# One hybrid block step: pooling, LRU, convolution branches, gates and MLP

A Trainium2 kernel in Tile, and a series of changes to it. Each change is traced through the code, then its result is given.

The kernel carries 264 tokens (256 prompt, 8 sample) through one block, with 16 feature tiles of 128 partitions. Weight chunks of up to 1024 columns stream from `wall` into six `raw` slots (the first half of chunk 0 comes from `first_in`); `split` turns each into a high and a low part in `whi` and `wlo`, three steps ahead of use, and TensorE adds three products per tile into PSUM tiles of tag `acc`. The chunk loop counts steps in `now`; `later` and the stage queues place the vector, scalar and GpSimd work of the branches between the matmuls of successive chunks. No semaphore is written by hand: the tracked read and write dependencies on tiles, and the release of slots within a tag, order the engines and the transfers.

## The inputs

The reference program's inputs, by name, type and shape:

~~~text
x_prompt: float32 [1, 256, 2048]
x_sample: float32 [8, 1, 2048]
state_pool: float32 [1, 8, 15, 512]
state_lru_conv: float32 [1, 8, 3, 1024]
state_lru_h: float32 [1, 8, 1024]
state_conf_conv: float32 [1, 8, 30, 512]
g_mix: float32 [1, 2048]
w_in: float32 [1, 2048, 3584]
w_pool_grp: float32 [1, 4, 128, 128]
pool_scale: float32 [1, 512]
w_pool_br: float32 [1, 512, 2048]
w_lru_conv: float32 [1, 4, 1024]
b_lru_conv: float32 [1, 1024]
w_lru_a: float32 [1, 8, 128, 128]
b_lru_a: float32 [1, 1024]
w_lru_x: float32 [1, 8, 128, 128]
b_lru_x: float32 [1, 1024]
lru_lambda: float32 [1, 1024]
w_lru_br: float32 [1, 1024, 2048]
w_conf_conv: float32 [1, 31, 512]
b_conf_conv: float32 [1, 512]
g_conf: float32 [1, 512]
b_conf: float32 [1, 512]
w_conf_br: float32 [1, 512, 2048]
w_gate: float32 [1, 2048, 6144]
b_gate: float32 [1, 6144]
w_out: float32 [1, 2048, 2048]
g_mlp: float32 [1, 2048]
w_up: float32 [1, 2048, 8192]
w_down: float32 [1, 8192, 2048]
g_final: float32 [2048]
~~~

## The kernel

This version passes the check below.

~~~python
from contextlib import ExitStack
import numpy as np
import concourse.bass as bass
import concourse.tile as tile
from concourse import mybir
from concourse._compat import with_exitstack
F32 = mybir.dt.float32
F32R = mybir.dt.float32r
AF = mybir.ActivationFunctionType
ALU = mybir.AluOpType
AX = mybir.AxisListType
P = 128
D = 2048
TP = 256
TS = 8
N = TP + TS
KD = D // P
EPS = 1e-6
LN_EXP = "natural_log_exp_and_others"
ROOT = "abs_reciprocal_sqrt_and_small"
GELU_C = 1.5957691216057308
GELU_K = 0.044715
_PARAMS = [("pool_scale", 4), ("w_lru_conv", 32), ("b_lru_conv", 8), ("b_lru_a", 8),
           ("b_lru_x", 8), ("lru_lambda", 8), ("w_conf_conv", 124), ("b_conf_conv", 4), ("g_conf", 4),
           ("b_conf", 4), ("b_gate", 48), ("g_mlp", 16), ("g_final", 16), ("count", 16)]
PCOL, _at = {}, 0
for _n, _c in _PARAMS:
    PCOL[_n] = (_at, _at + _c)
    _at += _c
NPAR = _at
S_POOL, S_LC, S_CC, S_H = 0, 512, 768, 1760
S_IN = 1824
O_POOL, O_LC, O_CC, O_H = 1824, 1884, 1908, 2028
S_OUT = 2036
CH = 1024
NRAW = 6
NHI = 4
LRU_AT = ((4, 1), (4, 3), (4, 5), (4, 6))
WARM = 11
DUAL = 4
AHEAD = 3
X_AT = {0: (4,), 1: (5,), 2: (6, 7), 3: (8, 9), 4: (10, 11), 5: (12, 13), 6: (14, 15)}
def weight_plan():
    groups = [("w_in", 0, 16, m) for m in (1, 2, 0, 3, 4, 6, 5)]
    for g in range(4):
        groups += [("w_gate", 0, 16, t) for t in ((0, 4, 1), (5,), (2, 6), (3, 7))[g]]
        groups += [("w_pool_br", 0, 4, g), ("w_lru_br", 0, 8, g)]
    for g in range(4):
        groups += [("w_gate", 0, 16, 8 + g)]
        groups += [("w_conf_br", 0, 4, m) for m in ((), (), (0, 1), (2, 3))[g]]
    groups += [("w_out", 0, 16, m) for m in range(4)]
    for q in range(4):
        groups += [("w_up", 0, 16, q * 4 + m) for m in range(4)]
        groups += [("w_down", q * 16, 16, m) for m in range(4)]
    chunks = [("dual", 0, k, CH) for k in range(DUAL)]
    for gi, (name, _, k, m) in enumerate(groups):
        for c in range(DUAL // 2 if gi < 2 else 0, k // 2):
            chunks.append(("dense", gi, c, CH))
            if name == "w_in" and (m, c) in LRU_AT:
                chunks.append(("lru", LRU_AT.index((m, c)), 0, 512))
            if (name, m) == ("w_gate", 0) and c == 3:
                chunks += [("grp", 0, 0, 512), ("none", 0, 0, 0)]
    return groups, chunks
@with_exitstack
def hybrid_step(ctx: ExitStack, tc: tile.TileContext, first_in, x_in, par_in, st_in, wall, y_out, st_out):
    nc = tc.nc
    cpool = ctx.enter_context(tc.tile_pool(name="cpool", bufs=1))
    psum = ctx.enter_context(tc.tile_pool(name="psum", bufs=8, space=bass.MemoryType.PSUM))
    ctx.enter_context(tc.manual_schedule())
    def f(ap):
        return ap.bitcast(F32)
    raw = cpool.tile([P, NRAW, CH], F32, name="raw")
    whi = cpool.tile([P, NHI, CH], F32R, name="whi")
    wlo = cpool.tile([P, NHI, CH], F32R, name="wlo")
    qtmp = cpool.tile([P, 16 * N], F32, name="qtmp", tag="Q")
    GX = cpool.tile([P, KD + KD * N], F32, name="GX")
    X = GX[:, KD:].rearrange("p (k n) -> p k n", k=KD)
    A = cpool.tile([P, 32, N], F32R, name="A")
    B = [cpool.tile([P, 8, N], F32, name=f"tmp{i}", tag=f"B{i}") for i in range(4)]
    sums = cpool.tile([P, 16, N], F32R, name="sums", tag="L")
    G = cpool.tile([P, 24, N], F32, name="G")
    par = cpool.tile([P, NPAR], F32, name="par")
    st = cpool.tile([P, S_OUT], F32, name="st")
    rstd = cpool.tile([P, N], F32, name="rstd")
    ones = cpool.tile([P, P], F32, name="ones")
    ones_r = cpool.tile([P, P], F32R, name="ones_r")
    eps = cpool.tile([P, 1], F32, name="eps")
    sp = cpool.tile([P, 16], F32, name="sp")
    gfin = cpool.tile([P, KD], F32, name="gfin")
    def pv(name, i=None, n=1):
        a, b = PCOL[name]
        return par[:, a:b] if i is None else par[:, a + i:a + i + n]
    def acc():
        return psum.tile([P, 512], F32, name="acc", tag="acc")
    Gf = G.rearrange("p a n -> p (a n)")
    pext = qtmp[:, 2900:2900 + 4 * (15 + TP)].rearrange("p (g n) -> p g n", g=4)
    vext = B[3].rearrange("p a n -> p (a n)")[:, 8 * N - 4 * (30 + TP):].rearrange("p (g n) -> p g n", g=4)
    done = set()
    groups, chunks = weight_plan()
    n_pairs = len(chunks) // 2
    def dma_pair(p):
        s = (2 * p) % NRAW
        if p >= n_pairs:
            return
        if chunks[2 * p][3] == chunks[2 * p + 1][3] == CH:
            nc.sync.dma_start(raw[:, s:s + 2, :], wall[p].rearrange("p (a c) -> p a c", a=2))
        else:
            for h in range(2):
                if chunks[2 * p + h][3]:
                    dma_part(2 * p + h, 0, chunks[2 * p + h][3])
    def dma_part(c, a, b):
        nc.sync.dma_start(raw[:, c % NRAW, a:b], wall[c // 2, :, c % 2 * CH + a:c % 2 * CH + b])
    def dma_x(a, b, eng=nc.sync):
        a, b = KD * (a > 0) + a * N, KD + b * N
        eng.dma_start(GX[:, a:b], x_in[:, a:b])
    head = raw[:, NRAW - 1, :]
    HX, HW = KD, KD + N
    def split(j, s=None):
        if j >= len(chunks) or not chunks[j][3]:
            return
        r, h, lo = raw[:, j % NRAW, :], whi[:, j % NHI, :], wlo[:, j % NHI, :]
        if s is None:
            s = slice(0, chunks[j][3])
        elif s.stop <= 512:
            r = head[:, HW:HW + 512]
        nc.scalar.copy(h[:, s], r[:, s])
        nc.vector.tensor_tensor(lo[:, s], r[:, s], f(h[:, s]), op=ALU.subtract)
    def sent(x):
        return x.rearrange("p (t j) -> p j t", t=2)
    def halves(x):
        return x.rearrange("p (t j) -> p t j", t=2)
    def res(ps):
        return ps[:, :N].rearrange("p (j t) -> p t j", t=2)
    def spread(prompt, sample, ps, f):
        r, h = res(ps), N // 2
        for d, a, t in ((prompt[:, :h], r[:, 0, :], slice(0, h)), (prompt[:, h:], r[:, 1, :TP - h], slice(h, TP)),
                        (sample, r[:, 1, TP - h:], slice(TP, N))):
            nc.vector.tensor_tensor(d, a, f[:, t], op=ALU.mult)
    def mm3(ps, whi_t, wlo_t, xh, xl, first, last):
        xh, xl = sent(xh), sent(xl)
        nc.tensor.matmul(ps[:, :N], whi_t, xh, start=first, stop=False)
        nc.tensor.matmul(ps[:, :N], whi_t, xl, start=False, stop=False)
        nc.tensor.matmul(ps[:, :N], wlo_t, xh, start=False, stop=last)
    queues = {"lru": [], "pool": [], "conf": []}
    ready_at = dict.fromkeys(queues, 0)
    credit = {"act": 0.0, "dve": 0.0, "pool": 0.0}
    income = {"act": 1.6, "dve": 1.4, "pool": 2.4}
    now = [0]
    delayed = []
    def stage(q, eng, cost, fns, gap=1):
        queues[q].append([eng, cost, list(fns), gap])
    def need(q, flag):
        queues[q].append(flag)
    def mark(q, flag):
        stage(q, "none", 0.0, [lambda: done.add(flag)], 0)
    def later(n, fn):
        delayed.append((now[0] + n, fn))
    def run_bg():
        if "lru" in done:
            income.update(act=1.3, dve=1.0)
        for item in [d for d in delayed if d[0] <= now[0]]:
            delayed.remove(item)
            item[1]()
        for e in credit:
            credit[e] = min(credit[e], 0.5 * income[e]) + income[e]
        for q, todo in queues.items():
            while todo and ready_at[q] <= now[0]:
                if isinstance(todo[0], str):
                    if todo[0] not in done:
                        break
                    todo.pop(0)
                    continue
                eng, cost, fns, gap = todo[0]
                if eng != "none" and credit[eng] < min(cost, income[eng]):
                    break
                fns.pop(0)()
                if eng != "none":
                    credit[eng] -= cost
                if not fns:
                    todo.pop(0)
                    ready_at[q] = now[0] + gap
    def spend(**kw):
        for e, c in kw.items():
            credit[e] -= c
    def root_seed(dst, ps, scale, load=True):
        if load:
            nc.scalar.preload_act_table_set(LN_EXP)
        nc.scalar.activation(dst, ps, AF.Ln, bias=eps, scale=scale)
        nc.scalar.activation(dst, dst, AF.Exp, scale=-0.5)
    def inverse_root(dst, ps, scale, t):
        root_seed(dst, ps, scale)
        nc.vector.tensor_tensor(t, dst, dst, op=ALU.mult)
        nc.vector.scalar_tensor_tensor(t, ps, EPS / scale, t, op0=ALU.add, op1=ALU.mult)
        nc.vector.tensor_scalar(t, t, -0.5 * scale, 1.5, op0=ALU.mult, op1=ALU.add)
        nc.vector.tensor_tensor(dst, dst, t, op=ALU.mult)
    def rms_close(total, hi, lo, wait=1):
        split_plain(hi, lo, total)
        spend(dve=0.35, act=0.4)
        def close():
            ps = total_mm(hi, lo)
            inverse_root(rstd, ps[:, :N], 1.0, G[:, 9, :])
            spend(dve=1.4, act=0.8)
        later(wait, close)
    def total_mm(hi, lo):
        ps = acc()
        nc.tensor.matmul(ps[:, :N], ones_r, hi, start=True, stop=False)
        nc.tensor.matmul(ps[:, :N], ones_r, lo, start=False, stop=True)
        return ps
    def split_scaled(hi, lo, x, g, dve=False):
        if dve:
            nc.vector.tensor_scalar(hi, x, g, None, op0=ALU.mult)
        else:
            nc.scalar.activation(hi, x, AF.Copy, scale=g)
        nc.vector.scalar_tensor_tensor(lo, x, g, f(hi), op0=ALU.mult, op1=ALU.subtract)
    def split_plain(hi, lo, x):
        nc.scalar.copy(hi, x)
        nc.vector.tensor_tensor(lo, x, f(hi), op=ALU.subtract)
    for a, b in ((0, HW + 256), (HW + 256, HW + 512)):
        nc.sync.dma_start(head[:, a:b], first_in[:, a:b])
    for k in (1, 0, 2, 3):
        dma_x(k, k + 1, nc.scalar)
    dma_part(0, 512, CH)
    dma_part(1, 0, CH)
    nc.vector.memset(ones, 1.0 / D)
    nc.vector.memset(f(ones_r), 1.0 / D)
    nc.vector.memset(eps, EPS)
    nc.scalar.preload_act_table_set(LN_EXP)
    warm = acc()
    for _ in range(WARM):
        nc.tensor.matmul(warm[:, :P], ones, ones, start=True, stop=True)
    dma_part(2, 0, CH)
    for c in (3, 4):
        dma_x(2 * c - 2, 2 * c)
        dma_part(c, 0, CH)
    el = B[0].rearrange("p a n -> p (a n)")[:, :8 * (TP + 3)].rearrange("p (a n) -> p a n", a=8)
    nc.gpsimd.memset(el[:, :, 0:3], 0.0)
    nc.gpsimd.memset(vext[:, :, 0:30], 0.0)
    nc.gpsimd.memset(pext[:, :, 0:15], 0.0)
    sq4 = G[:, 20:24, :]
    def x_tile(k):
        x, g = (X[:, k, :], GX[:, k:k + 1]) if k else (head[:, HX:HW], head[:, 0:1])
        split_scaled(A[:, k, :], A[:, 16 + k, :], x, g, k < 2)
    def x_squares(j):
        t = sq4 if j == 0 else G[:, 4 * (j % 2):4 * (j % 2) + 4, :]
        nc.scalar.activation(t, X[:, 4 * j:4 * j + 4, :], AF.Square)
        spend(act=1.1)
        def add():
            nc.vector.tensor_tensor(sq4, sq4, t, op=ALU.add)
            spend(dve=1.25)
        if j:
            later(1, add)
    def x_sum():
        nc.vector.tensor_tensor(sq4[:, 0:2, :], sq4[:, 0:2, :], sq4[:, 2:4, :], op=ALU.add)
        nc.vector.tensor_tensor(sq4[:, 0, :], sq4[:, 0, :], sq4[:, 1, :], op=ALU.add)
        spend(dve=1.2)
    def x_rms():
        rms_close(sq4[:, 0, :], sums[:, 0, :], sums[:, 1, :], 2)
        later(3, lru_x_scale)
    def softplus():
        sc = G[:, 8, :]
        t0, t1, t2, w, t4 = (sc[:, 8 * i:8 * i + 8] for i in range(5))
        lam = pv("lru_lambda")
        nc.scalar.activation(t0, lam, AF.Abs)
        nc.scalar.activation(w, t0, AF.Exp, scale=-1.0)
        nc.vector.tensor_scalar(t0, w, 2.0, None, op0=ALU.add)
        nc.vector.reciprocal(t1, t0)
        nc.vector.tensor_scalar(t4, lam, -1.0, 0.0, op0=ALU.mult, op1=ALU.max)
        eng = nc.gpsimd
        eng.tensor_tensor(t0, w, t1, op=ALU.mult)
        eng.tensor_tensor(t1, t0, t0, op=ALU.mult)
        terms = 10
        eng.memset(t2, 2.0 / (2 * terms + 1))
        for i in range(terms - 1, -1, -1):
            eng.tensor_tensor(t2, t2, t1, op=ALU.mult)
            eng.tensor_scalar(t2, t2, 1.0, 2.0 / (2 * i + 1), op0=ALU.mult, op1=ALU.add)
        eng.tensor_tensor(t2, t2, t0, op=ALU.mult)
        eng.tensor_tensor(t2, t2, t4, op=ALU.add)
        eng.tensor_scalar(sp[:, 0:8], t2, 4.0, 0.0, op0=ALU.mult, op1=ALU.add)
        eng.tensor_scalar(sp[:, 8:16], t2, -8.0, 0.0, op0=ALU.mult, op1=ALU.add)
    st_lc = st[:, S_LC:S_LC + 256].rearrange("p (c b k) -> p c b k", c=8, b=8)
    st_cc = st[:, S_CC:S_CC + 992].rearrange("p (c b k) -> p c b k", c=4, b=8)
    st_po = st[:, S_POOL:S_POOL + 512].rearrange("p (c b k) -> p c b k", c=4, b=8)
    st_h = st[:, S_H:S_H + 64].rearrange("p (c b) -> p c b", c=8)
    XC = G[:, 0:8, :]
    W = 15 + TP
    TM, GEL, RA, _ = B
    H = RA
    l_at = []
    def LH(s):
        if not l_at:
            l_at.append(cpool.tile([P, 16, N], F32R, name="LH", tag="L"))
        return l_at[0][:, s, :]
    def two(c):
        return slice(2 * c, 2 * c + 2)
    def lru_x_copy(ct, ps):
        nc.vector.tensor_copy(halves(CT[:, ct, :]), res(ps))
        spend(dve=0.42)
    def lru_x_scale():
        for d, c in ((el[:, 0:4, 3:], slice(0, TP)), (st_lc[:, 0:4, :, 3], slice(TP, N))):
            nc.vector.tensor_tensor(d, CT[:, :, c], rstd[:, None, c].to_broadcast([P, 4, d.shape[2]]), op=ALU.mult)
        spend(dve=1.4)
        lru_conv(range(4))
    def lru_x_evac(ct, ps):
        spread(el[:, ct, 3:], st_lc[:, ct, :, 3], ps, rstd)
        spend(dve=0.5)
    taps = []
    L = []
    def lru_conv(cts):
        if not taps:
            taps.append(cpool.tile([P, 16, N], F32, name="taps", tag="L"))
        w0 = PCOL["w_lru_conv"][0]
        cs = slice(cts[0], cts[0] + len(cts))
        def first(ct):
            w = w0 + 4 * ct + 3
            nc.scalar.activation(XC[:, ct, :TP], el[:, ct, 3:], AF.Identity, bias=pv("b_lru_conv", ct),
                                 scale=par[:, w:w + 1])
        def product(ct, k, dst):
            w = w0 + 4 * ct + k
            nc.scalar.activation(dst[:, ct, :TP], el[:, ct, k:k + TP], AF.Copy, scale=par[:, w:w + 1])
        def gather(src):
            nc.vector.tensor_tensor(XC[:, cs, :TP], XC[:, cs, :TP], src[:, cs, :TP], op=ALU.add)
        stage("lru", "act", 0.5, [lambda ct=ct: first(ct) for ct in cts], 0)
        for k in range(3):
            dst = (RA, GEL, taps[0])[k]
            stage("lru", "act", 0.5, [lambda ct=ct, k=k, d=dst: product(ct, k, d) for ct in cts], min(k, 1))
            if k:
                stage("lru", "dve", 1.25, [lambda d=(RA, GEL)[k - 1]: gather(d)], 0)
        stage("lru", "dve", 1.25, [lambda: gather(taps[0])])
    def lru_conv_sample():
        tmp = CT.rearrange("p c n -> p (c n)")[:, :256].rearrange("p (c b k) -> p c b k", c=8, b=8)
        xs = XC[:, :, TP:N]
        def products():
            wb = pv("w_lru_conv").rearrange("p (c k) -> p c k", c=8)[:, :, None, :].to_broadcast([P, 8, 8, 4])
            nc.gpsimd.tensor_tensor(tmp, st_lc, wb, op=ALU.mult)
            nc.gpsimd.tensor_copy(st[:, O_LC:O_LC + 24].rearrange("p (c k) -> p c k", c=8), el[:, :, TP:TP + 3])
        def sums():
            nc.vector.tensor_reduce(xs, tmp, op=ALU.add, axis=AX.X)
            nc.vector.tensor_tensor(xs, xs, pv("b_lru_conv")[:, :, None].to_broadcast([P, 8, 8]), op=ALU.add)
        stage("lru", "pool", 1.0, [products])
        stage("lru", "dve", 0.5, [sums])
    def stage_split(q, n, hi, lo, x, gap=1):
        stage(q, "act", 0.65, [lambda i=i: nc.scalar.copy(hi(i), x(i)) for i in range(n)])
        stage(q, "dve", 0.71, [lambda i=i: nc.vector.tensor_tensor(lo(i), x(i), f(hi(i)), op=ALU.subtract)
                               for i in range(n)], gap)
    def xc_parts(s):
        if not L:
            L.append(cpool.tile([P, 16, N], F32R, name="xcs", tag="L"))
        return L[0][:, s, :]
    def lo_two(t, at=8):
        return lambda c: xc_parts(slice(at + 2 * c, at + 2 * c + 2))
    def hi_two(t):
        return lambda c: xc_parts(slice(2 * c, 2 * c + 2))
    def lru_gate_mm(ct, c, j):
        assert "xc" in done
        hi, lo = whi[:, c % NHI, :], wlo[:, c % NHI, :]
        out = []
        for t in range(2):
            s = slice((2 * j + t) * P, (2 * j + t + 1) * P)
            ps = acc()
            mm3(ps, hi[:, s], lo[:, s], xc_parts(ct), xc_parts(8 + ct), True, True)
            out.append(ps)
        nc.scalar.activation(halves(RA[:, ct, :]), res(out[0]), AF.Sigmoid, bias=pv("b_lru_a", ct))
        nc.scalar.activation(halves(TM[:, ct, :]), res(out[1]), AF.Sigmoid, bias=pv("b_lru_x", ct))
        spend(act=1.0)
        if ct % 2:
            def times():
                nc.vector.tensor_tensor(XC[:, ct - 1:ct + 1, :], XC[:, ct - 1:ct + 1, :], TM[:, ct - 1:ct + 1, :],
                                        op=ALU.mult)
                spend(dve=0.71)
            later(1, times)
    def lru_tail():
        S = []
        def scratch():
            S.append(cpool.tile([P, 16, N], F32, name="lscr", tag="L")[:, 0:8, :])
        def tanh(ct):
            nc.scalar.activation(TM[:, ct, :], RA[:, ct, :], AF.Tanh, scale=sp[:, ct:ct + 1])
        def decay(ct):
            nc.scalar.activation(RA[:, ct, :], RA[:, ct, :], AF.Exp, scale=sp[:, 8 + ct:9 + ct])
        def reset():
            nc.gpsimd.memset(TM[:, :, 0:1], 1.0)
            nc.gpsimd.memset(RA[:, :, 0:1], 0.0)
        def root(c):
            if not S:
                scratch()
            nc.scalar.activation(S[0][:, two(c), :], TM[:, two(c), :], AF.Sqrt)
        def wide(c, dst, x):
            nc.vector.scalar_tensor_tensor(dst[:, two(c), :], RA[:, two(c), :], 1.0, x[:, two(c), :],
                                           op0=ALU.add, op1=ALU.mult)
        def a_of(c):
            nc.vector.tensor_scalar(TM[:, two(c), :], TM[:, two(c), :], -1.0, 1.0, op0=ALU.mult, op1=ALU.add)
        def times(c):
            nc.vector.tensor_tensor(RA[:, two(c), :], RA[:, two(c), :], XC[:, two(c), :], op=ALU.mult)
        def scan(ct):
            nc.vector.tensor_tensor_scan(H[:, ct, :TP], TM[:, ct, :TP], RA[:, ct, :TP], 0.0,
                                         op0=ALU.mult, op1=ALU.add)
        def sample():
            hs = H[:, :, TP:N]
            nc.gpsimd.tensor_tensor(TM[:, :, TP:N], TM[:, :, TP:N], st_h, op=ALU.mult)
            nc.gpsimd.tensor_tensor(hs, hs, TM[:, :, TP:N], op=ALU.add)
            nc.gpsimd.tensor_copy(st_h, hs)
            nc.gpsimd.tensor_copy(st[:, O_H:O_H + 8], H[:, :, TP - 1])
        c4 = range(4)
        stage("lru", "act", 0.52, [lambda ct=ct: tanh(ct) for ct in range(8)], 0)
        stage("lru", "act", 0.52, [lambda ct=ct: decay(ct) for ct in range(8)])
        stage("lru", "pool", 0.2, [reset])
        stage("lru", "act", 0.65, [lambda c=c: root(c) for c in c4])
        stage("lru", "dve", 0.75, [lambda c=c: wide(c, TM, TM) for c in c4], 0)
        stage("lru", "dve", 0.43, [lambda c=c: a_of(c) for c in c4], 0)
        stage("lru", "dve", 0.75, [lambda c=c: wide(c, RA, S[0]) for c in c4], 0)
        stage("lru", "dve", 0.71, [lambda c=c: times(c) for c in c4], 0)
        mark("lru", "b_term")
        stage("lru", "dve", 0.69, [lambda ct=ct: scan(ct) for ct in range(8)])
        stage("lru", "pool", 1.5, [sample])
    def gel_evac(ct, ps):
        assert "conv" in done
        nc.vector.tensor_tensor(halves(GEL[:, ct, :]), res(ps), halves(rstd), op=ALU.mult)
        spend(dve=0.4)
    def gelu(c0):
        cs = (c0, c0 + 1)
        def times(c, dst, t):
            nc.vector.tensor_tensor(dst[:, two(c), :], dst[:, two(c), :], t[:, two(c), :], op=ALU.mult)
        def act(c, src, func, **kw):
            nc.scalar.activation(TM[:, two(c), :], src[:, two(c), :], func, **kw)
        stage("lru", "act", 0.65, [lambda c=c: act(c, GEL, AF.Square) for c in cs], 0)
        stage("lru", "act", 0.65, [lambda c=c: act(c, TM, AF.Copy, bias=1.0, scale=GELU_K) for c in cs])
        stage("lru", "dve", 0.71, [lambda c=c: times(c, TM, GEL) for c in cs])
        stage("lru", "act", 0.65, [lambda c=c: act(c, TM, AF.Sigmoid, scale=GELU_C) for c in cs])
        stage("lru", "dve", 0.71, [lambda c=c: times(c, GEL, TM) for c in cs], 0)
        stage("lru", "dve", 0.71, [lambda c=c: times(c, GEL, H) for c in cs])
    CT = G[:, 12:16, :]
    SG = G[:, 16:20, :]
    VC = G[:, 20:24, :]
    def cb_evac(ct, ps):
        nc.vector.tensor_tensor(halves(SG[:, ct, :]), res(ps), halves(rstd), op=ALU.mult)
        spend(dve=0.43)
        if ct == 3:
            later(1, lambda: nc.scalar.activation(SG, SG, AF.Sigmoid))
            later(2, scaled)
    def scaled():
        nc.vector.tensor_tensor(SG, SG, rstd[:, None, :].to_broadcast([P, 4, N]), op=ALU.mult)
        spend(dve=1.25)
    def ca_evac(ct, ps):
        spread(vext[:, ct, 30:], st_cc[:, ct, :, 30], ps, SG[:, ct, :])
        spend(dve=0.5)
    def conf():
        wc = PCOL["w_conf_conv"][0]
        g4 = range(4)
        def start(ct):
            nc.scalar.activation(VC[:, ct, :TP], vext[:, ct, 30:], AF.Identity, bias=pv("b_conf_conv", ct),
                                 scale=par[:, wc + 31 * ct + 30:wc + 31 * ct + 31])
        def product(ct, k, dst):
            w = wc + 31 * ct + k
            nc.scalar.activation(dst[:, ct, :TP], vext[:, ct, k:k + TP], AF.Copy, scale=par[:, w:w + 1])
        def gather(src):
            nc.vector.tensor_tensor(VC[:, :, :TP], VC[:, :, :TP], src[:, :, :TP], op=ALU.add)
        tmp = CT.rearrange("p c n -> p (c n)")[:, :992].rearrange("p (c b k) -> p c b k", c=4, b=8)
        vs = VC[:, :, TP:N]
        def products():
            wb = pv("w_conf_conv").rearrange("p (c k) -> p c k", c=4)[:, :, None, :].to_broadcast([P, 4, 8, 31])
            nc.gpsimd.tensor_tensor(tmp, st_cc, wb, op=ALU.mult)
            nc.gpsimd.tensor_copy(st[:, O_CC:O_CC + 120].rearrange("p (c k) -> p c k", c=4), vext[:, :, TP:TP + 30])
        def sums():
            nc.vector.tensor_reduce(vs, tmp, op=ALU.add, axis=AX.X)
            nc.vector.tensor_tensor(vs, vs, pv("b_conf_conv")[:, :, None].to_broadcast([P, 4, 8]), op=ALU.add)
        def total(src):
            nc.vector.tensor_tensor(CT[:, 0:2, :], src[:, 0:2, :], src[:, 2:4, :], op=ALU.add)
            nc.vector.tensor_tensor(CT[:, 0, :], CT[:, 0, :], CT[:, 1, :], op=ALU.add)
        kept = []
        def ones_mm():
            kept.append(total_mm(Q(4), Q(12)))
        def wide(i):
            return CT[:, i, None, :].to_broadcast([P, 2, N])
        def act(ct):
            nc.scalar.activation(SG[:, ct, :], VC[:, ct, :], AF.Sigmoid, bias=pv("b_conf", ct), scale=pv("g_conf", ct))
        def affine(ct):
            nc.vector.tensor_scalar(VC[:, ct, :], VC[:, ct, :], pv("g_conf", ct), pv("b_conf", ct),
                                    op0=ALU.mult, op1=ALU.add)
        def mul(ct):
            nc.gpsimd.tensor_tensor(VC[:, ct, :], VC[:, ct, :], SG[:, ct, :], op=ALU.mult)
        q = "conf"
        stage(q, "pool", 2.6, [products])
        stage(q, "act", 0.5, [lambda ct=ct: start(ct) for ct in g4])
        stage(q, "dve", 1.4, [sums])
        for k in range(30):
            stage(q, "act", 0.5, [lambda ct=ct, k=k: product(ct, k, (CT, SG)[k % 2]) for ct in g4], 0 if k else 1)
            if k:
                stage(q, "dve", 1.25, [lambda k=k: gather((CT, SG)[1 - k % 2])])
        stage(q, "dve", 1.25, [lambda: gather(SG)])
        stage(q, "dve", 1.0, [lambda: total(VC)])
        stage(q, "act", 0.75, [lambda: split_plain(Q(4), Q(12), CT[:, 0, :])])
        stage(q, "none", 0.0, [ones_mm])
        stage(q, "act", 0.4, [lambda: nc.scalar.activation(CT[:, 2, :], kept[0][:, :N], AF.Copy, scale=4.0)])
        stage(q, "dve", 0.62, [lambda c=c: nc.vector.tensor_tensor(VC[:, two(c), :], VC[:, two(c), :], wide(2),
                                                                   op=ALU.subtract) for c in range(2)])
        stage(q, "act", 0.55, [lambda c=c: nc.scalar.activation(SG[:, two(c), :], VC[:, two(c), :], AF.Square)
                               for c in range(2)])
        stage(q, "dve", 1.0, [lambda: total(SG)])
        stage(q, "act", 0.75, [lambda: split_plain(Q(4), Q(12), CT[:, 0, :])])
        stage(q, "none", 0.0, [ones_mm])
        stage(q, "dve", 3.4, [lambda: inverse_root(CT[:, 3, :], kept[1][:, :N], 4.0, CT[:, 1, :])])
        stage(q, "dve", 0.62, [lambda c=c: nc.vector.tensor_tensor(VC[:, two(c), :], VC[:, two(c), :], wide(3),
                                                                   op=ALU.mult) for c in range(2)])
        mark(q, "normed")
        stage(q, "act", 0.45, [lambda ct=ct: act(ct) for ct in g4])
        stage(q, "dve", 0.3, [lambda ct=ct: affine(ct) for ct in g4])
        stage(q, "pool", 0.7, [lambda ct=ct: mul(ct) for ct in g4])
        mark(q, "swished")
        stage_split(q, 2, lambda c: Q(slice(4 + 2 * c, 6 + 2 * c)), lambda c: Q(slice(12 + 2 * c, 14 + 2 * c)),
                    lambda c: VC[:, 2 * c:2 * c + 2, :])
        mark(q, "conf")
    def pool_evac(gi, ps):
        spread(pext[:, gi, 15:], st_po[:, gi, :, 15], ps, rstd)
        spend(dve=0.5)
    Sa = qtmp[:, 0:4 * W].rearrange("p (g n) -> p g n", g=4)
    Sb = qtmp[:, 4 * W:7 * W].rearrange("p (g n) -> p g n", g=3)
    DU = G[:, 8:12, :]
    q_at = []
    def Q(s):
        if not q_at:
            q_at.append(cpool.tile([P, 16, N], F32R, name="Q", tag="Q"))
        return q_at[0][:, s, :]
    def pooling():
        def part(i, g0):
            return (pext, Sa, Sb, Sa, Sb)[i][:, g0 - (i in (2, 4)):, :]
        def add(i):
            lo = 1 << i
            dst, src = part(i + 1, i), part(i, i)
            nc.gpsimd.tensor_tensor(dst[:, :, 2 * lo - 1:], src[:, :, 2 * lo - 1:], src[:, :, lo - 1:W - lo],
                                    op=ALU.add)
        def rows():
            nc.gpsimd.tensor_copy(st[:, O_POOL:O_POOL + 60].rearrange("p (c k) -> p c k", c=4),
                                  pext[:, :, TP:TP + 15])
        def diff(gi):
            w = 2 << gi
            s = part(gi + 1, gi)[:, 0, 15:]
            d = DU[:, gi, :]
            u = pext[:, gi, 15:]
            nc.vector.scalar_tensor_tensor(d[:, 16:TP], s[:, 16:], 1.0 / w, u[:, 16:], op0=ALU.mult, op1=ALU.subtract)
            nc.vector.scalar_tensor_tensor(s[:, :16], pv("count"), 1.0 / w, s[:, :16], op0=ALU.max, op1=ALU.mult)
            nc.vector.tensor_tensor(d[:, :16], s[:, :16], u[:, :16], op=ALU.subtract)
            us = st_po[:, gi, :, 15]
            nc.vector.tensor_reduce(d[:, TP:N], st_po[:, gi, :, 16 - w:], op=ALU.add, axis=AX.X)
            nc.vector.scalar_tensor_tensor(d[:, TP:N], d[:, TP:N], 1.0 / w, us, op0=ALU.mult, op1=ALU.subtract)
        stage("pool", "pool", 2.0, [lambda i=i: add(i) for i in range(4)])
        stage("pool", "pool", 0.3, [rows], 0)
        stage("pool", "dve", 0.8, [lambda gi=gi: diff(gi) for gi in range(4)])
        stage_split("pool", 2, lambda c: Q(slice(2 * c, 2 * c + 2)), lambda c: Q(slice(8 + 2 * c, 10 + 2 * c)), lambda c: DU[:, 2 * c:2 * c + 2, :])
        mark("pool", "pool")
    def grp_mm(c):
        assert "pool" in done
        hi, lo = whi[:, c % NHI, :], wlo[:, c % NHI, :]
        for gi in range(4):
            s = slice(gi * P, (gi + 1) * P)
            ps = acc()
            mm3(ps, hi[:, s], lo[:, s], Q(gi), Q(8 + gi), True, True)
            nc.scalar.activation(halves(DU[:, gi, :]), res(ps), AF.Copy, scale=pv("pool_scale", gi))
        stage_split("pool", 2, lambda c: Q(slice(2 * c, 2 * c + 2)), lambda c: Q(slice(8 + 2 * c, 10 + 2 * c)), lambda c: DU[:, 2 * c:2 * c + 2, :])
        mark("pool", "grp")
    M = []
    def bpart(k):
        if not M:
            M.extend(cpool.tile([P, 8, N], F32R, name=f"xn2{i}", tag=f"B{i}") for i in range(4))
        return M[k // 8][:, k % 8, :], M[2 + k // 8][:, k % 8, :]
    def merged(k):
        if k < 8:
            return LH(k), LH(8 + k)
        return A[:, k, :], A[:, 16 + k, :]
    def gate_tile(br, g, m):
        if br == 2:
            return G[:, 4 * g + m, :]
        if br and g % 2:
            return GEL[:, m, :]
        return G[:, g % 2 * 8 + br * 4 + m, :]
    def partial(k):
        return (TM if k < 8 else RA)[:, k % 8, :]
    def gate_evac(br, g, m, ps):
        assert {"b_term", "grp"} <= done and (br != 1 or g % 2 == 0 or "lru" in done) and ("conf" in done or br < 2 or g < 3)
        t = gate_tile(br, g, m)
        nc.vector.tensor_tensor(halves(t), res(ps), halves(rstd), op=ALU.mult)
        def rest():
            nc.scalar.activation(t, t, AF.Sigmoid, bias=pv("b_gate", br * 16 + g * 4 + m))
            spend(act=0.5)
        spend(dve=0.43)
        later(1 + m // 2, rest)
    def branch_evac(br, g, m, ps):
        assert "grp" in done and (br < 1 or "lru" in done) and (br < 2 or "conf" in done)
        t = gate_tile(br, g, m)
        k = g * 4 + m
        nc.vector.tensor_tensor(halves(t), res(ps), halves(t), op=ALU.mult)
        spend(dve=0.43)
        if br == 1:
            nc.gpsimd.tensor_tensor(partial(k), t, gate_tile(0, g, m), op=ALU.add)
            spend(pool=0.8)
        if br == 2:
            nc.gpsimd.tensor_tensor(t, t, partial(k), op=ALU.add)
            spend(pool=0.8)
            later_split(*merged(k), t, 1)
    def later_split(hi, lo, x, n):
        def one():
            nc.scalar.copy(hi, x)
            spend(act=0.4)
        def other():
            nc.vector.tensor_tensor(lo, x, f(hi), op=ALU.subtract)
            spend(dve=0.35)
        later(n, one)
        later(n + 1, other)
    sq2 = G[:, 20, :]
    def out_evac(m, ps):
        nc.vector.tensor_tensor(halves(X[:, m, :]), halves(X[:, m, :]), res(ps), op=ALU.add)
        spend(dve=0.4)
        hi, lo = bpart(m)
        def one():
            nc.scalar.activation(hi, X[:, m, :], AF.Copy, scale=pv("g_mlp", m))
            square_add(m)
            spend(act=0.8)
        def other():
            nc.vector.scalar_tensor_tensor(lo, X[:, m, :], pv("g_mlp", m), f(hi),
                                           op0=ALU.mult, op1=ALU.subtract)
            spend(dve=0.35)
        later(m % 4 // 2, one)
        later(m % 4 // 2 + 1, other)
        if m == KD - 1:
            later(4, lambda: rms_close(sq2, A[:, 0, :], A[:, 16, :]))
    def square_add(m, add=True):
        t = sq2 if m == 0 else G[:, 21 + m % 3, :]
        nc.scalar.activation(t, X[:, m, :], AF.Square)
        if m and add:
            nc.gpsimd.tensor_tensor(sq2, sq2, t, op=ALU.add)
    def hid(q, k):
        if q % 2 == 0:
            return A[:, k, :], A[:, 16 + k, :]
        return LH(k), Q(k)
    def up_evac(q, m, ps):
        hi, lo = hid(q, m)
        t = G[:, m % 8, :]
        nc.vector.scalar_tensor_tensor(halves(t), res(ps), 0.0, halves(rstd), op0=ALU.max, op1=ALU.mult)
        spend(dve=0.4)
        def one():
            nc.scalar.activation(t, t, AF.Square)
            nc.scalar.copy(hi, t)
            spend(act=0.8)
        def other():
            nc.vector.tensor_tensor(lo, t, f(hi), op=ALU.subtract)
            spend(dve=0.35)
        later(1 + m % 4 // 2, one)
        later(2 + m % 4 // 2, other)
    def half(h):
        return slice(h * (N // 2), (h + 1) * (N // 2))
    def down_evac(q, m, ps):
        if (q, m) == (3, KD - 1):
            for h in range(2):
                nc.vector.tensor_tensor(X[:, m, half(h)], X[:, m, half(h)], res(ps)[:, h, :], op=ALU.add)
                later(0, lambda h=h: nc.scalar.activation(G[:, 21 + m % 3, half(h)], X[:, m, half(h)], AF.Square))
            return
        nc.vector.tensor_tensor(halves(X[:, m, :]), halves(X[:, m, :]), res(ps), op=ALU.add)
        spend(dve=0.4)
        if q == 3:
            def rest():
                square_add(m, m < KD - 2)
                nc.scalar.activation(X[:, m, :], X[:, m, :], AF.Copy, scale=gfin[:, m:m + 1])
            later(0 if m >= KD - 4 else 1 + m % 4 // 2, rest)
    def group(gi):
        name, k0, _, m = groups[gi]
        if name == "w_in":
            def rhs(i):
                return A[:, i, :], A[:, 16 + i, :]
            fn = {0: pool_evac, 1: lru_x_copy, 2: lambda c, p: lru_x_evac(4 + c, p), 3: gel_evac,
                  4: lambda c, p: gel_evac(4 + c, p), 5: ca_evac, 6: cb_evac}[m]
            return rhs, fn
        if name == "w_gate":
            return (lambda i: (A[:, i, :], A[:, 16 + i, :])), (lambda c, p: gate_evac(m // 4, m % 4, c, p))
        if name == "w_pool_br":
            assert "grp" in done
            return (lambda i: (Q(i), Q(8 + i))), (lambda c, p: branch_evac(0, m, c, p))
        if name == "w_lru_br":
            assert "lru" in done
            return (lambda i: (LH(i), LH(8 + i))), (lambda c, p: branch_evac(1, m, c, p))
        if name == "w_conf_br":
            assert "conf" in done
            return (lambda i: (Q(4 + i), Q(12 + i))), (lambda c, p: branch_evac(2, m, c, p))
        if name == "w_out":
            return merged, (lambda c, p: out_evac(m * 4 + c, p))
        if name == "w_up":
            return bpart, (lambda c, p: up_evac(m // 4, (m % 4) * 4 + c, p))
        q = k0 // 16
        return (lambda i: hid(q, i)), (lambda c, p: down_evac(q, m * 4 + c, p))
    def after(gi):
        name, _, _, m = groups[gi]
        if name == "w_in":
            if m == 2:
                lru_conv(range(4, 8))
                lru_conv_sample()
                mark("lru", "conv")
                stage_split("lru", 4, hi_two(L), lo_two(L), lambda c: XC[:, 2 * c:2 * c + 2, :])
                mark("lru", "xc")
            elif m == 5:
                conf()
            elif m == 0:
                pooling()
            elif m in (3, 4):
                if m == 4:
                    gelu(0)
                    gelu(2)
                    stage_split("lru", 4, lambda c: LH(two(c)), lambda c: LH(slice(8 + 2 * c, 10 + 2 * c)),
                                lambda c: GEL[:, two(c), :])
                    mark("lru", "lru")
    def dual_mm(k):
        rhs, _ = group(0)
        xh, xl = rhs(k)
        def one(b, w, x, first):
            ps = dual[b // 4][b % 4]
            nc.tensor.matmul(ps[:, :N], w[:, k % NHI, b * P:(b + 1) * P], sent(x), start=first, stop=False)
        products = ((whi, xh, k == 0), (whi, xl, False), (wlo, xh, False))
        if k == 0:
            for w, x, first in products:
                for b in range(8):
                    one(b, w, x, first)
        else:
            for b in range(8):
                for w, x, first in products:
                    one(b, w, x, first)
    def tile_mm(i, c, kt, m, rhs, pss, stop):
        s = slice(kt * 512 + m * P, kt * 512 + (m + 1) * P)
        xh, xl = rhs(2 * c + kt)
        mm3(pss[m], whi[:, i % NHI, s], wlo[:, i % NHI, s], xh, xl, c == 0 and kt == 0, stop)
    x_tile(0)
    for a, b in ((0, 256), (256, 512), (512, CH)):
        split(0, slice(a, b))
    for k in (1, 2):
        x_tile(k)
        split(k)
    x_tile(3)
    dma_x(8, 10)
    dma_part(5, 0, CH)
    dma_x(10, 12)
    dma_part(6, 0, CH)
    dma_x(12, 14)
    dma_part(7, 0, CH)
    dma_x(14, 16)
    dual = [[acc() for _ in range(4)] for _ in range(2)]
    pss = None
    for i, ch in enumerate(chunks):
        now[0] = i
        split(i + AHEAD)
        if i == 12:
            softplus()
            nc.vector.tensor_scalar(gfin, pv("g_final"), -0.5, None, op0=ALU.mult)
        if i % 2 == 0:
            dma_pair((i + 8) // 2)
        if i == 2:
            nc.sync.dma_start(par, par_in)
            nc.sync.dma_start(st[:, :S_IN], st_in)
        for k in X_AT.get(i, ()):
            x_tile(k)
        kind, gi, c, _ = ch
        if kind == "dual":
            dual_mm(c)
        elif kind == "dense":
            rhs, fn = group(gi)
            n = groups[gi][2] // 2
            if gi < 2:
                pss = dual[gi]
            elif c == 0:
                pss = [acc() for _ in range(4)]
            if i < len(chunks) - 2:
                for kt in range(2):
                    for m in range(4):
                        tile_mm(i, c, kt, m, rhs, pss, c == n - 1 and kt == 1)
            elif i == len(chunks) - 1:
                for m in range(4):
                    for b in range(4):
                        tile_mm(i - 1 + b // 2, c - 1 + b // 2, b % 2, m, rhs, pss, b == 3)
            if c == n - 1:
                for m in range(4):
                    fn(m, pss[m])
                after(gi)
        elif kind == "lru":
            for j in range(2):
                lru_gate_mm(2 * gi + j, i, j)
            if gi == 3:
                lru_tail()
        elif kind == "grp":
            grp_mm(i)
        if i == len(chunks) - 4:
            nc.scalar.preload_act_table_set(ROOT)
        if i == 140:
            nc.gpsimd.dma_start(st_out, st)
        if 5 <= i < 9:
            x_squares(i - 5)
        if i == 9:
            later(0, x_sum)
            later(0, x_rms)
        run_bg()
    while delayed:
        now[0] += 1
        run_bg()
    assert not any(queues.values())
    n = N // 2
    ps = [acc(), acc()]
    for h in range(2):
        for k, t in enumerate((20, 21 + (KD - 2) % 3, 21 + (KD - 1) % 3)):
            nc.tensor.matmul(ps[h][:, half(h)], ones, G[:, t, half(h)], start=k == 0, stop=k == 2)
    Y = raw.rearrange("p a c -> p (a c)")[:, :KD * N].rearrange("p (h k n) -> p h k n", h=2, k=KD)
    sq, t, total, late = (G[:, 9 + i, :] for i in range(4))
    early = acc()
    for h in range(2):
        nc.scalar.activation(rstd[:, half(h)], ps[h][:, half(h)], AF.Abs_reciprocal_sqrt, bias=eps)
        nc.scalar.activation(sq[:, half(h)], rstd[:, half(h)], AF.Square)
    nc.scalar.activation(X[:, KD - 1, :], X[:, KD - 1, :], AF.Copy, scale=gfin[:, KD - 1:KD])
    c = half(0)
    nc.vector.scalar_tensor_tensor(t[:, c], ps[0][:, c], EPS, sq[:, c], op0=ALU.add, op1=ALU.mult)
    nc.vector.scalar_tensor_tensor(early[:, c], t[:, c], -3.0, rstd[:, c], op0=ALU.add, op1=ALU.mult)
    c = half(1)
    nc.scalar.activation(total[:, c], ps[1][:, c], AF.Identity, bias=eps)
    nc.gpsimd.tensor_tensor(t[:, c], total[:, c], sq[:, c], op=ALU.mult)
    nc.gpsimd.tensor_scalar(t[:, c], t[:, c], 1.0, -3.0, op0=ALU.mult, op1=ALU.add)
    nc.gpsimd.tensor_tensor(late[:, c], t[:, c], rstd[:, c], op=ALU.mult)
    pieces = [(0, a, b) for a, b in ((0, 3), (3, 8), (8, 16))]
    pieces += [(1, a, b) for a, b in ((0, 8), (8, 13), (13, 16))]
    for i, (h, a, b) in enumerate(pieces):
        by = (early, late)[h]
        nc.vector.tensor_tensor(Y[:, h, a:b, :], X[:, a:b, half(h)],
                                by[:, None, half(h)].to_broadcast([P, b - a, n]), op=ALU.mult)
        (nc.sync, nc.scalar)[i % 2].dma_start(y_out[:, h, a:b, :], Y[:, h, a:b, :])
def _vec(a):
    return a.reshape(-1, P).T
def _taps(a):
    k, c = a.shape
    return a.reshape(k, c // P, P).transpose(2, 1, 0).reshape(P, -1)
def _rows(a, pad):
    b, r, c = a.shape
    out = np.zeros((P, c // P, b, r + pad), a.dtype)
    out[..., :r] = a.reshape(b, r, c // P, P).transpose(3, 2, 0, 1)
    return out.reshape(P, -1)
def _stream(w):
    groups, chunks = weight_plan()
    out = np.zeros((len(chunks) // 2, P, 2, CH), w["w_in"].dtype)
    blocks = np.stack([w["w_lru_a"], w["w_lru_x"]], 1)
    for i, (kind, gi, c, n) in enumerate(chunks):
        if kind == "dense":
            name, k0, _, m = groups[gi]
            a = w[name][(k0 + 2 * c) * P:(k0 + 2 * c + 2) * P, m * 512:(m + 1) * 512].reshape(2, P, 512)
        elif kind == "dual":
            a = np.concatenate([w["w_in"][c * P:(c + 1) * P, m * 512:(m + 1) * 512] for m in (1, 2)], 1)[None]
        elif kind == "lru":
            a = blocks[2 * gi:2 * gi + 2].reshape(4, P, P)
        elif kind == "grp":
            a = w["w_pool_grp"]
        else:
            continue
        out[i // 2, :, i % 2, :n] = a.transpose(1, 0, 2).reshape(P, n)
    return out.reshape(-1, P, 2 * CH)
def kernel(**inputs):
    import concourse.bacc as _bacc
    from concourse.bass_utils import run_bass_kernel_spmd as _run
    a = {n: np.asarray(v) for n, v in inputs.items()}
    tok = np.concatenate([a["x_prompt"][0], a["x_sample"][:, 0]], 0)
    x = np.concatenate([_vec(a["g_mix"][0]), tok.reshape(N, KD, P).transpose(2, 1, 0).reshape(P, KD * N)], 1)
    count = np.array([1.0 / (t + 1) for t in range(16)], np.float32)
    par = []
    for n, _ in _PARAMS:
        if n == "count":
            par.append(np.broadcast_to(count, (P, 16)))
        elif n in ("w_lru_conv", "w_conf_conv"):
            par.append(_taps(a[n][0]))
        else:
            par.append(_vec(a[n].reshape(-1)))
    par = np.ascontiguousarray(np.concatenate(par, 1))
    st = np.ascontiguousarray(np.concatenate([
        _rows(a["state_pool"][0], 1), _rows(a["state_lru_conv"][0], 1), _rows(a["state_conf_conv"][0], 1),
        _rows(a["state_lru_h"][0][:, None, :], 0)], 1))
    wall = _stream({n: a[n][0] for n in ("w_in", "w_pool_grp", "w_pool_br", "w_lru_a", "w_lru_x", "w_lru_br",
                                         "w_conf_br", "w_gate", "w_out", "w_up", "w_down")})
    nc = _bacc.Bacc("TRN2", target_bir_lowering=False, num_devices=1)
    w0 = a["w_in"][0][:P, 512:1024]
    arrays = {"first_dram": np.ascontiguousarray(np.concatenate([x[:, :KD + N], w0], 1)), "x_dram": x, "par_dram": par, "st_dram": st, "wall_dram": wall}
    args = [nc.dram_tensor(n, v.shape, mybir.dt.from_np(v.dtype), kind="ExternalInput").ap()
            for n, v in arrays.items()]
    args.append(nc.dram_tensor("y_dram", (P, 2, KD, N // 2), F32, kind="ExternalOutput").ap())
    args.append(nc.dram_tensor("so_dram", (P, S_OUT), F32, kind="ExternalOutput").ap())
    with tile.TileContext(nc) as tc:
        hybrid_step(tc, *args)
    r = _run(nc, [arrays], core_ids=[0])
    y, so = r.results[0]["y_dram"], r.results[0]["so_dram"]
    y = y.reshape(P, 2, KD, N // 2).transpose(1, 3, 2, 0).reshape(N, D)
    yp = np.ascontiguousarray(y[:TP])[None]
    ys = np.ascontiguousarray(y[TP:])[:, None]
    def rows_s(at, c, k):
        v = so[:, at:at + c * TS * k].reshape(P, c, TS, k)[..., 1:]
        return np.ascontiguousarray(v.transpose(2, 3, 1, 0).reshape(1, TS, k - 1, c * P))
    def rows_p(at, c, k):
        v = so[:, at:at + c * k].reshape(P, c, k)
        return np.ascontiguousarray(v.transpose(2, 1, 0).reshape(1, 1, k, c * P))
    h_s = np.ascontiguousarray(so[:, S_H:S_H + 64].reshape(P, 8, TS).transpose(2, 1, 0).reshape(1, TS, 1024))
    h_p = np.ascontiguousarray(so[:, O_H:O_H + 8].T.reshape(1, 1, 1024))
    return (yp, ys, rows_p(O_POOL, 4, 15), rows_p(O_LC, 8, 3), h_p, rows_p(O_CC, 4, 30),
            rows_s(S_POOL, 4, 16), rows_s(S_LC, 8, 4), h_s, rows_s(S_CC, 4, 31))
~~~

## The check

Each version is built for the chip and then run in the instruction-level simulator with its race detector on. The run must end, and the outputs must be finite and agree with the reference within bounds. A version can fail by a data race (a PSUM bank conflict among them), a semaphore race, a deadlock, NaN or inf, wrong values, a read of memory that it has not written, or a refusal by the build. The simulator fills memory that was never written with NaN and refuses most reads of bytes that still belong to an earlier tile. Tile gives a tile its slot at its first write; tiles of one tag take their slots in the order in which the code first writes them, while other ready work may be reordered; a deadlock over slots is found when the kernel is built.

## Change 1, to the kernel above

~~~diff
--- before.py
+++ after.py
@@ -238,8 +238,7 @@
     nc.gpsimd.memset(pext[:, :, 0:15], 0.0)
     sq4 = G[:, 20:24, :]
     def x_tile(k):
-        x, g = (X[:, k, :], GX[:, k:k + 1]) if k else (head[:, HX:HW], head[:, 0:1])
-        split_scaled(A[:, k, :], A[:, 16 + k, :], x, g, k < 2)
+        split_scaled(A[:, k, :], A[:, 16 + k, :], X[:, k, :], GX[:, k:k + 1], k < 2)
     def x_squares(j):
         t = sq4 if j == 0 else G[:, 4 * (j % 2):4 * (j % 2) + 4, :]
         nc.scalar.activation(t, X[:, 4 * j:4 * j + 4, :], AF.Square)
@@ -254,8 +253,8 @@
         nc.vector.tensor_tensor(sq4[:, 0, :], sq4[:, 0, :], sq4[:, 1, :], op=ALU.add)
         spend(dve=1.2)
     def x_rms():
-        rms_close(sq4[:, 0, :], sums[:, 0, :], sums[:, 1, :], 2)
-        later(3, lru_x_scale)
+        rms_close(sq4[:, 0, :], sums[:, 0, :], sums[:, 1, :])
+        later(2, lru_x_scale)
     def softplus():
         sc = G[:, 8, :]
         t0, t1, t2, w, t4 = (sc[:, 8 * i:8 * i + 8] for i in range(5))
~~~

The change makes `x_tile` take tile 0 and its gain from `X` and `GX` instead of `head`, and schedules `close` one step and `lru_x_scale` two steps after `x_rms`. Two things are to be checked: whether `dma_x(0, 1)` fills the gain columns and tile 0 of `GX` before `x_tile(0)` reads them, and whether `close` writes `rstd` and finishes with `sums` before `lru_x_scale` and `taps` follow.

`dma_x(0, 1)` computes `a = 0` and `b = 16 + 264 = 280`, so one transfer fills `GX[:, 0:280]`: the 16 gain columns and tile 0 of `X`. It stands in `for k in (1, 0, 2, 3)`, ahead of `x_tile(0)`, and both operands that `split_scaled` now reads lie in those columns. The read-after-write dependency on `GX` makes `x_tile(0)` wait for the transfer. `head` is still read by the first two parts of `split(0)`, and `dma_part(5, 0, CH)` still follows them.

At step 9 `run_bg` calls the last `add`, `x_sum` and `x_rms` in that order. `x_rms` writes `sums` through `split_plain` and puts `close` at step 10 and `lru_x_scale` at step 11. The matmuls of `total_mm`, which are the last readers of `sums`, and the writes of `rstd` are issued one step before `lru_x_scale` reads `rstd`. Its other input, `CT`, was filled by `lru_x_copy` at step 9. `taps` shares the single slot of tag `L`, and its first write is queued at step 11, after those readers of `sums`.

Verdict: it passes the check.

Result: the version passed the check.

## Change 2, on top of change 1

~~~diff
--- before.py
+++ after.py
@@ -36,7 +36,7 @@
 NRAW = 6
 NHI = 4
 LRU_AT = ((4, 1), (4, 3), (4, 5), (4, 6))
-WARM = 11
+WARM = 8
 DUAL = 4
 AHEAD = 3
 X_AT = {0: (4,), 1: (5,), 2: (6, 7), 3: (8, 9), 4: (10, 11), 5: (12, 13), 6: (14, 15)}
@@ -62,7 +62,7 @@
                 chunks += [("grp", 0, 0, 512), ("none", 0, 0, 0)]
     return groups, chunks
 @with_exitstack
-def hybrid_step(ctx: ExitStack, tc: tile.TileContext, first_in, x_in, par_in, st_in, wall, y_out, st_out):
+def hybrid_step(ctx: ExitStack, tc: tile.TileContext, x_in, par_in, st_in, wall, y_out, st_out):
     nc = tc.nc
     cpool = ctx.enter_context(tc.tile_pool(name="cpool", bufs=1))
     psum = ctx.enter_context(tc.tile_pool(name="psum", bufs=8, space=bass.MemoryType.PSUM))
@@ -113,16 +113,13 @@
     def dma_x(a, b, eng=nc.sync):
         a, b = KD * (a > 0) + a * N, KD + b * N
         eng.dma_start(GX[:, a:b], x_in[:, a:b])
-    head = raw[:, NRAW - 1, :]
-    HX, HW = KD, KD + N
-    def split(j, s=None):
+    def split(j, half=None):
         if j >= len(chunks) or not chunks[j][3]:
             return
         r, h, lo = raw[:, j % NRAW, :], whi[:, j % NHI, :], wlo[:, j % NHI, :]
-        if s is None:
-            s = slice(0, chunks[j][3])
-        elif s.stop <= 512:
-            r = head[:, HW:HW + 512]
+        s = slice(0, chunks[j][3])
+        if half is not None:
+            s = slice(half * 512, half * 512 + 512)
         nc.scalar.copy(h[:, s], r[:, s])
         nc.vector.tensor_tensor(lo[:, s], r[:, s], f(h[:, s]), op=ALU.subtract)
     def sent(x):
@@ -200,7 +197,7 @@
             ps = total_mm(hi, lo)
             inverse_root(rstd, ps[:, :N], 1.0, G[:, 9, :])
             spend(dve=1.4, act=0.8)
-        later(wait, close)
+        later(1, close)
     def total_mm(hi, lo):
         ps = acc()
         nc.tensor.matmul(ps[:, :N], ones_r, hi, start=True, stop=False)
@@ -215,11 +212,10 @@
     def split_plain(hi, lo, x):
         nc.scalar.copy(hi, x)
         nc.vector.tensor_tensor(lo, x, f(hi), op=ALU.subtract)
-    for a, b in ((0, HW + 256), (HW + 256, HW + 512)):
-        nc.sync.dma_start(head[:, a:b], first_in[:, a:b])
-    for k in (1, 0, 2, 3):
+    for k in range(DUAL):
         dma_x(k, k + 1, nc.scalar)
-    dma_part(0, 512, CH)
+    for h in range(2):
+        dma_part(0, h * 512, h * 512 + 512)
     dma_part(1, 0, CH)
     nc.vector.memset(ones, 1.0 / D)
     nc.vector.memset(f(ones_r), 1.0 / D)
@@ -229,7 +225,7 @@
     for _ in range(WARM):
         nc.tensor.matmul(warm[:, :P], ones, ones, start=True, stop=True)
     dma_part(2, 0, CH)
-    for c in (3, 4):
+    for c in range(3, 6):
         dma_x(2 * c - 2, 2 * c)
         dma_part(c, 0, CH)
     el = B[0].rearrange("p a n -> p (a n)")[:, :8 * (TP + 3)].rearrange("p (a n) -> p a n", a=8)
@@ -723,14 +719,12 @@
         xh, xl = rhs(2 * c + kt)
         mm3(pss[m], whi[:, i % NHI, s], wlo[:, i % NHI, s], xh, xl, c == 0 and kt == 0, stop)
     x_tile(0)
-    for a, b in ((0, 256), (256, 512), (512, CH)):
-        split(0, slice(a, b))
+    split(0, 0)
+    split(0, 1)
     for k in (1, 2):
         x_tile(k)
         split(k)
     x_tile(3)
-    dma_x(8, 10)
-    dma_part(5, 0, CH)
     dma_x(10, 12)
     dma_part(6, 0, CH)
     dma_x(12, 14)
@@ -788,6 +782,7 @@
             x_squares(i - 5)
         if i == 9:
             later(0, x_sum)
+        if i == 10:
             later(0, x_rms)
         run_bg()
     while delayed:
@@ -814,8 +809,8 @@
     nc.gpsimd.tensor_tensor(t[:, c], total[:, c], sq[:, c], op=ALU.mult)
     nc.gpsimd.tensor_scalar(t[:, c], t[:, c], 1.0, -3.0, op0=ALU.mult, op1=ALU.add)
     nc.gpsimd.tensor_tensor(late[:, c], t[:, c], rstd[:, c], op=ALU.mult)
-    pieces = [(0, a, b) for a, b in ((0, 3), (3, 8), (8, 16))]
-    pieces += [(1, a, b) for a, b in ((0, 8), (8, 13), (13, 16))]
+    pieces = [(0, a, b) for a, b in ((0, 2), (2, 5), (5, 10), (10, 16))]
+    pieces += [(1, a, b) for a, b in ((0, 6), (6, 11), (11, 14), (14, 16))]
     for i, (h, a, b) in enumerate(pieces):
         by = (early, late)[h]
         nc.vector.tensor_tensor(Y[:, h, a:b, :], X[:, a:b, half(h)],
@@ -871,8 +866,7 @@
     wall = _stream({n: a[n][0] for n in ("w_in", "w_pool_grp", "w_pool_br", "w_lru_a", "w_lru_x", "w_lru_br",
                                          "w_conf_br", "w_gate", "w_out", "w_up", "w_down")})
     nc = _bacc.Bacc("TRN2", target_bir_lowering=False, num_devices=1)
-    w0 = a["w_in"][0][:P, 512:1024]
-    arrays = {"first_dram": np.ascontiguousarray(np.concatenate([x[:, :KD + N], w0], 1)), "x_dram": x, "par_dram": par, "st_dram": st, "wall_dram": wall}
+    arrays = {"x_dram": x, "par_dram": par, "st_dram": st, "wall_dram": wall}
     args = [nc.dram_tensor(n, v.shape, mybir.dt.from_np(v.dtype), kind="ExternalInput").ap()
             for n, v in arrays.items()]
     args.append(nc.dram_tensor("y_dram", (P, 2, KD, N // 2), F32, kind="ExternalOutput").ap())
~~~

The change removes `first_in` and `head`, loads chunk 0 in halves from `wall`, issues chunk 5 earlier, moves `x_rms` to step 10, and cuts the output into eight pieces. Two things are to be checked: whether each `raw` slot holds its chunk when `split` reads it and is refilled only afterwards, and whether `rstd` is written before `lru_x_scale` and `lru_x_evac` read it.

Chunk c goes to slot `c % 6`. The two halves of chunk 0 and chunks 1 to 5 are loaded from `wall` into slots 0 to 5 ahead of the first `split`. `dma_part(6, 0, CH)` and `dma_part(7, 0, CH)` reuse slots 0 and 1 after `split(0, 1)` and `split(1)`. In the loop an even step i runs `split(i + AHEAD)` before `dma_pair((i + 8) // 2)`, which loads chunks i + 8 and i + 9 over chunks i + 2 and i + 3. Both of those have been split, so every refill is a tracked write after a read and every split a tracked read after a write.

At step 9 the last `add` and then `x_sum` write `sq4`. `x_rms` follows at step 10, and `later(1, close)` puts the writes of `rstd` at step 11. `lru_x_scale` reads it at step 12 and `lru_x_evac` at step 15, when group 1 ends, so both are issued after the writer.

The eight pieces cover 2 + 3 + 5 + 6 and 6 + 5 + 3 + 2 tiles, which is all 16 in each half.

Verdict: it passes the check.

Result: the version passed the check.

## Change 3, on top of change 2

~~~diff
--- before.py
+++ after.py
@@ -36,7 +36,7 @@
 NRAW = 6
 NHI = 4
 LRU_AT = ((4, 1), (4, 3), (4, 5), (4, 6))
-WARM = 8
+WARM = 11
 DUAL = 4
 AHEAD = 3
 X_AT = {0: (4,), 1: (5,), 2: (6, 7), 3: (8, 9), 4: (10, 11), 5: (12, 13), 6: (14, 15)}
@@ -190,7 +190,7 @@
         nc.vector.scalar_tensor_tensor(t, ps, EPS / scale, t, op0=ALU.add, op1=ALU.mult)
         nc.vector.tensor_scalar(t, t, -0.5 * scale, 1.5, op0=ALU.mult, op1=ALU.add)
         nc.vector.tensor_tensor(dst, dst, t, op=ALU.mult)
-    def rms_close(total, hi, lo, wait=1):
+    def rms_close(total, hi, lo):
         split_plain(hi, lo, total)
         spend(dve=0.35, act=0.4)
         def close():
~~~

The change raises `WARM` from 8 to 11 and drops the `wait` parameter from `rms_close`. Two things are to be checked: whether no caller passes `wait` and no line of `rms_close` still reads it, and whether the PSUM slot of `warm` is free, after the added matmuls, when the ninth `acc` tile needs it.

`x_rms` calls `rms_close(sq4[:, 0, :], sums[:, 0, :], sums[:, 1, :])`, and `out_evac` calls `rms_close(sq2, A[:, 0, :], A[:, 16, :])`. Each passes three positional arguments. In the version it starts from, the body schedules `later(1, close)`, and `close` uses `hi`, `lo`, `rstd` and `G` but not `wait`. No caller passes `wait` and no line reads it.

`warm` is the first tile of tag `acc`, and the pool has `bufs=8`. `dual_mm(0)` first writes the eight `dual` tiles in the order b = 0 to 7, so `dual[1][3]` is the ninth tile, and it cannot be placed until the slot of `warm` is released. The only accessors of `warm` are its eleven matmuls, which read `ones`, set by an earlier vector memset. Nothing reads `warm`.

The Trainium skill, page "TensorE: Matmul & The Clock Gate", states that matmuls start and complete in program order, and all eleven precede `dual_mm(0)`. The release therefore waits on nothing issued later. The first product into every `dual` tile has `start` true, so what `warm` left is overwritten.

Verdict: it passes the check.

Result: the version passed the check.

## Change 4, to the kernel above

~~~diff
--- before.py
+++ after.py
@@ -200,7 +200,7 @@
             ps = total_mm(hi, lo)
             inverse_root(rstd, ps[:, :N], 1.0, G[:, 9, :])
             spend(dve=1.4, act=0.8)
-        later(wait, close)
+        later(1, close)
     def total_mm(hi, lo):
         ps = acc()
         nc.tensor.matmul(ps[:, :N], ones_r, hi, start=True, stop=False)
~~~

The change makes `rms_close` schedule `close` one step later in every case, whatever `wait` its caller passes. Two things are to be checked: whether `total_mm`, issued a step earlier for `x_rms`, finds `sums` written and a PSUM slot of tag `acc` that can be released to it, and whether `rstd` is written before `lru_x_scale` reads it.

At step 9 `x_rms`, through `rms_close`, calls `split_plain`, which writes `sums[:, 0, :]` and `sums[:, 1, :]`; `close` now falls on step 10 in place of 11. `total_mm` is issued after those writes and depends on them. `warm` and the eight `dual` tiles come before its PSUM tile, so it is the tenth of tag `acc` on eight slots. Group 0 ends with chunk 9, and at step 9 `lru_x_copy` empties the four tiles of `dual[0]` before `run_bg` is called. Those copies read what matmuls of group 0 wrote and are issued before `close`, so a slot comes free without it, while `dual[1]` keeps its four until step 15.

`later(3, lru_x_scale)` still means step 12. `inverse_root` writes `rstd` at step 10 with `G[:, 9, :]` as scratch; `x_squares` uses tiles 0 to 7 and 20 to 23 of `G`, and `CT` is 12 to 15, so no live value is lost. `lru_x_scale` reads `rstd` two steps later, `lru_x_evac` at step 15. `out_evac` passes no `wait` and keeps its single step.

Verdict: it passes the check.

Result: the version passed the check.

## Change 5, to the kernel above

~~~diff
--- before.py
+++ after.py
@@ -229,7 +229,7 @@
     for _ in range(WARM):
         nc.tensor.matmul(warm[:, :P], ones, ones, start=True, stop=True)
     dma_part(2, 0, CH)
-    for c in (3, 4):
+    for c in range(3, 6):
         dma_x(2 * c - 2, 2 * c)
         dma_part(c, 0, CH)
     el = B[0].rearrange("p a n -> p (a n)")[:, :8 * (TP + 3)].rearrange("p (a n) -> p a n", a=8)
~~~

The change extends the setup loop to c = 5, so `dma_x(8, 10)` and `dma_part(5, 0, CH)` are issued there as well as after `x_tile(3)`. Two things are to be checked: whether `raw` slot 5 still holds the `first_in` data when `x_tile(0)` and the first parts of `split(0)` read `head`, and whether the second load of `X` tiles 8 and 9 is ordered before their readers.

`head` is `raw[:, NRAW - 1, :]`, which is slot 5. The `first_in` transfers fill columns 0:16 with gains, 16:280 with tile 0 and 280:792 with the first 512 weight columns of chunk 0. With c = 5 the loop issues `dma_part(5, 0, CH)`, and 5 % 6 = 5, so chunk 5 overwrites all 1024 columns. That load stands before `x_tile(0)` and `split(0, ...)`. The tracked dependencies put it after `first_in` and make both readers wait for it. Every byte is written and ordered, but `x_tile(0)` scales columns 16:280 of chunk 5 by its column 0, and the first two parts of `split(0, ...)` take columns 280:792 of chunk 5 as the first 512 weight columns of chunk 0.

The repeated `dma_x(8, 10)` brings the same columns of `x_in`, and its first readers, `x_tile(8)` and `x_tile(9)`, come at step 3, after both loads. That place holds.

`A[:, 0, :]` and `A[:, 16, :]` feed all seven `w_in` groups and every `w_gate` group, so the new state rows of all branches and both token outputs are computed from wrong operands.

Verdict: it gives wrong values.

Result: the version gave wrong values.

~~~text
output 0 (1, 256, 2048): relative error 2.627e-01 (under 2e-2 is asked for); farthest at (0, 171, 7): 1.234190583229065 for -0.11477246135473251
output 1 (8, 1, 2048): relative error 1.191e-01 (under 2e-2 is asked for); farthest at (2, 0, 645): -0.7850847840309143 for -1.2894539833068848
output 2 (1, 1, 15, 512): relative error 2.524e-01 (under 2e-2 is asked for); farthest at (0, 0, 3, 186): 0.2218616008758545 for 1.2606345415115356
output 3 (1, 1, 3, 1024): relative error 2.590e-01 (under 2e-2 is asked for); farthest at (0, 0, 0, 460): 0.8788684010505676 for 1.8170801401138306
output 4 (1, 1, 1024): relative error 2.453e-01 (under 2e-2 is asked for); farthest at (0, 0, 892): -0.6504603028297424 for -1.3395593166351318
[cut]
~~~
